# Score computation and evacuation of the two widest decay levels in the HGRN2 mixer, restricted to sub-blocks

A Trainium2 kernel in raw Bass, reviewed for correctness before it was run.

## The reference

~~~python
import jax, jax.numpy as jnp
from jax import lax
import numpy as np
D_MODEL = 1024
BATCH = 1
SEQ = 256
DEPTH = 2
DEC_BATCH = 8
DEC_SEQ = 8
PAST_LEN = 2048
PAGE_SIZE = 128
MIX_WIDTH = D_MODEL
A_WIDTH = MIX_WIDTH // 2
B_WIDTH = MIX_WIDTH - A_WIDTH
CHUNK_A = 128
A_HEADS = 4
A_HEAD_DIM = A_WIDTH // A_HEADS
B_EXPAND = 128
B_HEADS = B_WIDTH // B_EXPAND
B_DK = B_EXPAND
B_DV = B_WIDTH // B_HEADS
B_QK = B_HEADS * B_DK
CHUNK_B = 64
IN_COLS = 2 * A_WIDTH + 2 * B_QK + 2 * B_WIDTH
SPLITS = [A_WIDTH, 2 * A_WIDTH, 2 * A_WIDTH + B_QK, 2 * A_WIDTH + 2 * B_QK, 2 * A_WIDTH + 2 * B_QK + B_WIDTH]
D_FF = 2816
N_EXPERTS = 8
TOP_K = 2
N_DENSE = (DEPTH + 1) // 2
N_MOE = DEPTH // 2
ALPHA = (2.0 * DEPTH) ** 0.25
BETA = (8.0 * DEPTH) ** -0.25
LN_EPS = 1e-5
RMS_EPS = 1e-6
kernel_name = "hymba_gmlp_hgrn2_deepnorm_adaln_moe_step"
def layer_norm(x, w, b):
    xf = x.astype(jnp.float32)
    mu = jnp.mean(xf, -1, keepdims=True)
    var = jnp.mean(jnp.square(xf - mu), -1, keepdims=True)
    return ((xf - mu) * lax.rsqrt(var + LN_EPS) * w.astype(jnp.float32) + b.astype(jnp.float32)).astype(x.dtype)
def chunk_spatial_gate(u, vn, w_s, b_s):
    bsz, t_len = u.shape[:2]
    n_chunks = -(-t_len // CHUNK_A)
    pad = n_chunks * CHUNK_A - t_len
    vp = jnp.pad(vn, ((0, 0), (0, pad), (0, 0), (0, 0))).reshape(bsz, n_chunks, CHUNK_A, A_HEADS, A_HEAD_DIM)
    causal = jnp.tril(jnp.ones((CHUNK_A, CHUNK_A), bool))
    w = jnp.where(causal[None], w_s, 0)
    mixed = jnp.einsum('hts,bcshd->bcthd', w, vp) + b_s.T[None, None, :, :, None]
    mixed = mixed.reshape(bsz, n_chunks * CHUNK_A, A_HEADS, A_HEAD_DIM)[:, :t_len]
    return u * mixed
def hgrn2_chunked(q, k, logf, v, s0):
    bsz, t_len = q.shape[:2]
    c_len = CHUNK_B if t_len >= CHUNK_B else t_len
    n_chunks = -(-t_len // c_len)
    pad = n_chunks * c_len - t_len
    def prep(a):
        a = jnp.pad(a, ((0, 0), (0, pad), (0, 0), (0, 0)))
        return a.reshape(bsz, n_chunks, c_len, a.shape[2], a.shape[3]).transpose(1, 0, 3, 2, 4)
    qc, kc, gc, vc = prep(q), prep(k), prep(logf), prep(v)
    causal = jnp.tril(jnp.ones((c_len, c_len), bool))[:, :, None]
    def step(s, xs):
        qb, kb, gb, vb = xs
        bcum = jnp.cumsum(gb, axis=2)
        diff = bcum[:, :, :, None, :] - bcum[:, :, None, :, :]
        decay = jnp.exp(jnp.where(causal, diff, -jnp.inf))
        scores = jnp.einsum('bhtd,bhsd,bhtsd->bhts', qb, kb, decay)
        o = jnp.einsum('bhts,bhsv->bhtv', scores, vb) + jnp.einsum('bhtd,bhdv->bhtv', qb * jnp.exp(bcum), s)
        blast = bcum[:, :, -1:, :]
        s_new = jnp.exp(blast[:, :, 0, :])[..., None] * s + jnp.einsum('bhsd,bhsv->bhdv', kb * jnp.exp(blast - bcum), vb)
        return s_new, o
    s_fin, o = lax.scan(step, s0, (qc, kc, gc, vc))
    o = o.transpose(1, 0, 3, 2, 4).reshape(bsz, n_chunks * c_len, q.shape[2], v.shape[3])[:, :t_len]
    return o, s_fin
def token_mixer(h, s0, w_in, w_out, a_ln_w, a_ln_b, a_ws, a_bs, lb, b_norm_w):
    bsz, t_len, _ = h.shape
    proj = jnp.einsum('btd,de->bte', h, w_in)
    u, v, q, f, i, g = jnp.split(proj, SPLITS, axis=-1)
    u = jax.nn.gelu(u, approximate=False)
    vn = layer_norm(jax.nn.gelu(v, approximate=False), a_ln_w, a_ln_b)
    a_out = chunk_spatial_gate(u.reshape(bsz, t_len, A_HEADS, A_HEAD_DIM),
                               vn.reshape(bsz, t_len, A_HEADS, A_HEAD_DIM), a_ws, a_bs).reshape(bsz, t_len, A_WIDTH)
    lbh = lb.reshape(B_HEADS, B_DK)
    fg = lbh + (1.0 - lbh) * jax.nn.sigmoid(f.astype(jnp.float32).reshape(bsz, t_len, B_HEADS, B_DK))
    qq = jax.nn.silu(q.astype(jnp.float32)).reshape(bsz, t_len, B_HEADS, B_DK)
    ii = i.astype(jnp.float32).reshape(bsz, t_len, B_HEADS, B_DV)
    o, s_new = hgrn2_chunked(qq, 1.0 - fg, jnp.log(fg), ii, s0.astype(jnp.float32))
    o = o * lax.rsqrt(jnp.mean(o * o, -1, keepdims=True) + RMS_EPS) * b_norm_w.astype(jnp.float32)
    b_out = o.reshape(bsz, t_len, B_WIDTH) * jax.nn.silu(g.astype(jnp.float32))
    mix = jnp.concatenate([a_out, b_out.astype(h.dtype)], axis=-1)
    y = jnp.einsum('bte,ed->btd', mix, w_out)
    start = CHUNK_A * ((t_len - 1) // CHUNK_A)
    return y, s_new.astype(s0.dtype), vn[:, start:]
def swiglu(h, wg, wu, wd):
    return jnp.einsum('btf,fd->btd', jax.nn.silu(jnp.einsum('btd,df->btf', h, wg)) * jnp.einsum('btd,df->btf', h, wu), wd)
def moe_swiglu(h, w_router, e_gate, e_up, e_down):
    probs = jax.nn.softmax(jnp.einsum('btd,de->bte', h, w_router).astype(jnp.float32), axis=-1)
    top_v, top_i = lax.top_k(probs, TOP_K)
    top_v = top_v / jnp.sum(top_v, -1, keepdims=True)
    combine = jnp.sum(jax.nn.one_hot(top_i, N_EXPERTS, dtype=jnp.float32) * top_v[..., None], axis=-2)
    y = jnp.zeros_like(h)
    for e in range(N_EXPERTS):
        y = y + combine[..., e:e + 1].astype(h.dtype) * swiglu(h, e_gate[e], e_up[e], e_down[e])
    return y
def trunk(x, c, s_all, w_ada, b_ada, w_in, w_out, a_ln_w, a_ln_b, a_ws, a_bs, lb_all, b_norm_w,
          ln1_w, ln1_b, ln2_w, ln2_b, w_ff_gate, w_ff_up, w_ff_down, w_router, e_gate, e_up, e_down):
    c_act = jax.nn.silu(c)
    states, vrows = [], []
    for l in range(DEPTH):
        mod = jnp.einsum('bd,de->be', c_act, w_ada[l]) + b_ada[l]
        sh1, sc1, gt1, sh2, sc2, gt2 = [m[:, None, :] for m in jnp.split(mod, 6, axis=-1)]
        h = x * (1.0 + sc1) + sh1
        y, s_new, vn = token_mixer(h, s_all[l], w_in[l], w_out[l], a_ln_w[l], a_ln_b[l], a_ws[l], a_bs[l],
                                   lb_all[l], b_norm_w[l])
        x = layer_norm(ALPHA * x + gt1 * y, ln1_w[l], ln1_b[l])
        h = x * (1.0 + sc2) + sh2
        if l % 2 == 0:
            f_out = swiglu(h, w_ff_gate[l // 2], w_ff_up[l // 2], w_ff_down[l // 2])
        else:
            f_out = moe_swiglu(h, w_router[l // 2], e_gate[l // 2], e_up[l // 2], e_down[l // 2])
        x = layer_norm(ALPHA * x + gt2 * f_out, ln2_w[l], ln2_b[l])
        states.append(s_new)
        vrows.append(vn)
    return x, jnp.stack(states, axis=0), jnp.stack(vrows, axis=0)
def setup_inputs(seed: int = 0) -> dict:
    key = jax.random.key(seed)
    ks = jax.random.split(key, 32)
    def nrm(k, shape, scale):
        return jax.random.normal(k, shape, jnp.float32) * scale
    d = D_MODEL
    gate_offset = jnp.concatenate([jnp.zeros((2 * d,), jnp.float32), jnp.ones((d,), jnp.float32),
                                   jnp.zeros((2 * d,), jnp.float32), jnp.ones((d,), jnp.float32)])
    return {
        'x_prompt': nrm(ks[0], (BATCH, SEQ, d), 1.0),
        'x_sample': nrm(ks[1], (DEC_BATCH, DEC_SEQ, d), 1.0),
        'state_hgrn': nrm(ks[2], (DEPTH, DEC_BATCH, B_HEADS, B_DK, B_DV), 0.5),
        'c_prompt': nrm(ks[3], (BATCH, d), 1.0),
        'c_sample': nrm(ks[4], (DEC_BATCH, d), 1.0),
        'w_ada': nrm(ks[5], (DEPTH, d, 6 * d), 0.2 * d ** -0.5),
        'b_ada': nrm(ks[6], (DEPTH, 6 * d), 0.02) + gate_offset,
        'w_in': nrm(ks[7], (DEPTH, d, IN_COLS), d ** -0.5),
        'w_out': nrm(ks[8], (DEPTH, MIX_WIDTH, d), BETA * MIX_WIDTH ** -0.5),
        'a_ln_w': 1.0 + nrm(ks[9], (DEPTH, A_WIDTH), 0.02),
        'a_ln_b': nrm(ks[10], (DEPTH, A_WIDTH), 0.02),
        'a_ws': nrm(ks[11], (DEPTH, A_HEADS, CHUNK_A, CHUNK_A), CHUNK_A ** -0.5),
        'a_bs': 1.0 + nrm(ks[12], (DEPTH, A_HEADS, CHUNK_A), 0.02),
        'lb_logits': nrm(ks[13], (DEPTH, B_QK), 0.5),
        'b_norm_w': 1.0 + nrm(ks[14], (DEPTH, B_DV), 0.02),
        'ln1_w': 1.0 + nrm(ks[15], (DEPTH, d), 0.02),
        'ln1_b': nrm(ks[16], (DEPTH, d), 0.02),
        'ln2_w': 1.0 + nrm(ks[17], (DEPTH, d), 0.02),
        'ln2_b': nrm(ks[18], (DEPTH, d), 0.02),
        'w_ff_gate': nrm(ks[19], (N_DENSE, d, D_FF), d ** -0.5),
        'w_ff_up': nrm(ks[20], (N_DENSE, d, D_FF), d ** -0.5),
        'w_ff_down': nrm(ks[21], (N_DENSE, D_FF, d), BETA * D_FF ** -0.5),
        'w_router': nrm(ks[22], (N_MOE, d, N_EXPERTS), d ** -0.5),
        'e_gate': nrm(ks[23], (N_MOE, N_EXPERTS, d, D_FF), d ** -0.5),
        'e_up': nrm(ks[24], (N_MOE, N_EXPERTS, d, D_FF), d ** -0.5),
        'e_down': nrm(ks[25], (N_MOE, N_EXPERTS, D_FF, d), BETA * D_FF ** -0.5),
    }
def reference(x_prompt, x_sample, state_hgrn, c_prompt, c_sample, w_ada, b_ada, w_in, w_out, a_ln_w, a_ln_b,
              a_ws, a_bs, lb_logits, b_norm_w, ln1_w, ln1_b, ln2_w, ln2_b, w_ff_gate, w_ff_up, w_ff_down,
              w_router, e_gate, e_up, e_down):
    p = jax.nn.softmax(lb_logits.astype(jnp.float32), axis=0)
    lb_all = jnp.cumsum(p, axis=0) - p[0:1]
    weights = (w_ada, b_ada, w_in, w_out, a_ln_w, a_ln_b, a_ws, a_bs, lb_all, b_norm_w,
               ln1_w, ln1_b, ln2_w, ln2_b, w_ff_gate, w_ff_up, w_ff_down, w_router, e_gate, e_up, e_down)
    s_prompt0 = jnp.zeros((DEPTH, x_prompt.shape[0], B_HEADS, B_DK, B_DV), state_hgrn.dtype)
    y_prompt, state_hgrn_prompt, chunkv_prompt = trunk(x_prompt, c_prompt, s_prompt0, *weights)
    y_sample, state_hgrn_sample, chunkv_sample = trunk(x_sample, c_sample, state_hgrn, *weights)
    return (y_prompt, y_sample, state_hgrn_prompt, state_hgrn_sample, chunkv_prompt, chunkv_sample)
_drawn_inputs = setup_inputs
def setup_inputs(seed=0):
    import zlib
    import numpy as np
    out = dict(_drawn_inputs(seed))
    spreads = {}
    factors = {'a_ln_w': 8.018, 'a_ln_b': 8.204, 'a_bs': 4.836, 'b_norm_w': 6.038}
    for name, (base, spread) in spreads.items():
        noise = np.random.default_rng([zlib.crc32(name.encode()), seed]).standard_normal(out[name].shape)
        drawn = base * np.exp(spread * noise) if base else spread * noise
        out[name] = __import__('jax').numpy.asarray(drawn.astype(out[name].dtype))
    for name, factor in factors.items():
        out[name] = (out[name] * factor).astype(out[name].dtype)
    return out
~~~

## The kernel before

This version passed the check below.

Parts that the change does not touch are left out, as marked.

~~~python
from contextlib import ExitStack
import concourse.bass as bass
from concourse import mybir
ALU = mybir.AluOpType
ACT = mybir.ActivationFunctionType
AX = mybir.AxisListType
F32 = mybir.dt.float32
F32R = mybir.dt.float32r
I32 = mybir.dt.int32
P = 128
class Signal:
    def __init__(self, sem, per=1, base=0):
        self.sem, self.per, self.base = sem, per, base
    def at(self, turn, i=0):
        return turn * self.per + (self.base + i + 1)
def hybrid_trunk(nc, x_prompt, x_sample, state_hgrn, c_prompt, c_sample, w_ada, b_ada, w_in, w_out,
                 a_ln_w, a_ln_b, a_ws, a_bs, lb_logits, b_norm_w, ln1_w, ln1_b, ln2_w, ln2_b,
                 w_ff_gate, w_ff_up, w_ff_down, w_router, e_gate, e_up, e_down,
                 y_prompt, y_sample, st_prompt, st_sample, chunkv_prompt, chunkv_sample):
    D = x_prompt.shape[2]
    TP = x_prompt.shape[1]
    NB, DS = x_sample.shape[0], x_sample.shape[1]
    TS = NB * DS
    T = TP + TS
    DEPTH = w_ada.shape[0]
    KD = D // P
    H = a_ws.shape[1]
    AW = H * P
    NE = w_router.shape[2]
    DFF = w_ff_gate.shape[2]
    ALPHA = (2.0 * DEPTH) ** 0.25
    LN_EPS, RMS_EPS = 1e-5, 1e-6
    NM = 6 * KD
    NC = 1 + NB
    TILES = [(0, P), (P, P), (TP, TS)]
    NT = len(TILES)
    VTILES = [(0, 0, P), (1, P, P), (2, TP, TS)]
    H2 = [(half, t) for half in range(2) for t in range(NT)]
    OUT_BANK = (0, 1, 2, 4, 6, 5)
    POOL_OUT = (0, 1)
    CW = 256
    SLOT = KD * CW
    NFC = DFF // CW
    LEVELS = [64, 32, 16, 8, 4, 2, 1]
    NL = len(LEVELS) + 1
    DIAG, FINAL = 0, NL - 1
    assert TP == 2 * P and D == NFC * 0 + KD * P and DEPTH == 2 and DFF % CW == 0 and DS == 8
    WIN_ORDER = [6, 7, 4, 5, 8, 9, 2, 3, 0, 1, 10, 11]
    ADA_A = 2 * KD * P // CW
    NADA = 6 * D // CW
    NWIN = len(WIN_ORDER)
    NWO = D // CW
    RAW, SPL = 4, 3
    FFN_ORDER = [("gate", 0), ("up", 0)]
# ... lines 55 to 57 left out
    EB = [(c0, min(512, DFF - c0)) for c0 in range(0, DFF, 512)]
    NEB = len(EB)
    parts = [w // CW for _, w in EB]
    MOE_ORDER = []
# ... lines 62 to 73 left out
    MOE_AT = {key: i for i, key in enumerate(MOE_ORDER)}
    NR = len(MOE_ORDER)
# ... lines 76 to 79 left out
    NSPLIT = len(split_keys)
    NALL = DEPTH * NADA
    GROUPS = {(0, 3): 2, (1, 0): 2}
# ... lines 83 to 88 left out
    LATE = (6, 6, RAW)
    NEARLY = NALL - sum(LATE)
    LATE_AT = [NEARLY, NEARLY + LATE[0], NEARLY + LATE[0] + LATE[1]]
# ... lines 92 to 96 left out
    MOD_AT = 1 + min(w for (w, m), g in group_ada.items() if NADA - 1 in g)
# ... lines 98 to 114 left out
    TURNED = dict(zip(turned, (0, 1, 2, 3, 2, 3, 0, 2, 3, 0)))
# ... lines 116 to 127 left out
    RAW_USES = times[:RAW]
    MOE_RAW0 = ring
    assert NR % SPL == 0 and NR % RAW == 0 and all(w % CW == 0 for _, w in EB)
    with ExitStack() as ctx:
        def sb(name, shape, dt=F32, c=ctx):
            return c.enter_context(nc.sbuf_tensor(name, shape, dt))
        def signal(name, per=1, base=0):
            return Signal(ctx.enter_context(nc.semaphore(name)), per, base)
# ... lines 136 to 149 left out
        NV = NM + 4 * KD + H + 1
# ... lines 151 to 161 left out
        V_LB, V_BN = NM + 4 * KD, NM + 4 * KD + H
# ... lines 163 to 167 left out
        with ExitStack() as c1:
# ... lines 169 to 176 left out
            S = sb("S", [P, H, T], c=c1)
# ... lines 178 to 193 left out
            D_, Z = ze[:, 0], ze[:, 1]
# ... lines 195 to 199 left out
        with ExitStack() as c2:
# ... lines 201 to 208 left out
            G = sb("G", [P, NT, NE, P], F32R, c=c2)
# ... lines 210 to 237 left out
        with ExitStack() as c5:
# ... lines 239 to 241 left out
            GT = sb("GT", [P, T], F32R, c=c5)
        xg_hi, xg_lo = ([a[i] for a in (xg0, xg1)] for i in range(2))
        banks = ctx.enter_context(nc.psum_tensor("bank", [P, 8, 512], F32))
# ... lines 245 to 273 left out
        NEV = 4 * H + 4 * NT
# ... lines 275 to 355 left out
        NF = KD // 2
# ... lines 357 to 383 left out
        TQ = T // 4
        LN_SUM = 1.0 / (32.0 * D)
        QUARTER_SUMS, MEAN_SUMS, ROOT_ROWS = range(3)
        SUMS_COPIED, MEAN_SQUARED, ROOTED, MEAN_COPIED, ROOT_COPIED = range(5)
        VARIANCE, INVERSE = range(2)
# ... lines 389 to 407 left out
        def expert_source(e, kind, b, i):
            c0, w = EB[b]
            if kind == "down":
                return tiled(e_down[0, e])[:, c0 // P + 2 * i:c0 // P + 2 * i + 2, :]
            k0, nk = i * KD // parts[b], KD // parts[b]
            return tiled((e_gate if kind == "gate" else e_up)[0, e])[:, k0:k0 + nk, c0:c0 + w]
        def expert_slot(buf, s, kind, b):
            n = D if kind == "down" else EB[b][1]
# ... lines 416 to 472 left out
        def _(pool):
# ... lines 474 to 484 left out
            link(pool.memset(lvl_mask[:], 0.0))
            for i, h in enumerate(LEVELS):
                right = lvl_mask[:, i, :].rearrange("p (b two j) -> p b two j", two=2, j=h)[:, :, 1, :]
                nb = P // (2 * h)
# ... lines 489 to 494 left out
            link(pool.memset(keep[:, 0:TP].rearrange("p (a t) -> p a t", t=P)[:, :, 0:1], 0.0))
            link(pool.memset(keep[:, TP:T].rearrange("p (a t) -> p a t", t=DS)[:, :, 0:1], 0.0))
            link(pool.iota(col_iota[:], pattern=[[1, P]], base=0, channel_multiplier=0,
                           allow_small_or_imprecise_dtypes=True))
            link(pool.tensor_copy(rep8[:].rearrange("p (b s) -> p b s", s=DS),
                                  ident[0:DS, 0:DS].unsqueeze(1).to_broadcast([DS, NB, DS])))
            link(pool.affine_select(out=in_seq[:], in_=ones[0:TS, 0:NB], compare_op=ALU.is_ge, fill=0.0, base=0,
                                    pattern=[[-DS, NB]], channel_multiplier=1))
            link(pool.affine_select(out=in_seq[:], in_=in_seq[:], compare_op=ALU.is_ge, fill=0.0, base=DS - 1,
                                    pattern=[[DS, NB]], channel_multiplier=-1))
            link(pool.tensor_tensor(in_half[:], in_seq[:, 0:NB // 2], in_seq[:, NB // 2:NB], ALU.add))
            link(pool.affine_select(out=same_seq[:].rearrange("p (b s) -> p b s", s=DS),
                                    in_=in_seq[:].unsqueeze(2).to_broadcast([TS, NB, DS]), compare_op=ALU.is_ge,
                                    fill=0.0, base=0, pattern=[[DS, NB], [1, DS]], channel_multiplier=-1))
            link(pool.affine_select(out=lower_e[:], in_=ones[:, 0:NE * NE].rearrange("p (i j) -> p i j", j=NE),
                                    compare_op=ALU.is_ge, fill=0.0, base=-1, pattern=[[1, NE], [-1, NE]],
# ... lines 511 to 598 left out
        MOD_BEFORE = {ADA_A // 2: (0, 0), NADA // 2: (0, 1), NEARLY // 2: (1, 0), LATE_AT[2] // 2: (1, 1)}
        def scatter_bank(e, m):
            return (5, 7, 3, 4, 6)[m % 5] if e == NE - 1 else 0
        def gather_bank(p, f):
            return (0, 7, 3, 4)[f] if p == 0 else 0
        def score_rows(i, t):
            n = VTILES[t][2]
            if t == 2 and i == DIAG:
                return bank[7][0:n, 256:256 + H * n].rearrange("p (h t) -> p h t", h=H)
            return bank[3 + t][0:n, :].rearrange("p (h t) -> p h t", h=H)[:, :, 0:n]
# ... lines 609 to 611 left out
        TOP_K = 2
        MW = P + 2 * NE
        NROWS = 7 * DEPTH + 1
        HI_AHEAD = 2
# ... lines 616 to 618 left out
        def _(pe):
# ... lines 620 to 627 left out
            adas = [0]
            def ada(i, turn=True):
                w = slot_as(loaded(pe, ("ada", i)), "ada")
                p, half = divmod(i, 2)
# ... lines 632 to 634 left out
                if half == 0 and p == FREE_7 + 1 - FREE_7 % 2:
                    pe.wait_ge(ws_read.sem, ws_read.at(0, 1))
                    pe.wait_ge(P_read.sem, P_read.at(0, DIAG))
                b = bank[ada_bank(p)]
                for kk in range(KD // 2):
# ... lines 640 to 645 left out
            def ada_turn():
# ... lines 647 to 651 left out
                pe.matmul(bank[0][:, 4 * NC * c:4 * NC * (c + 1)], ada_wide, one_of_four,
                          start=True, stop=True).then_inc(ada_T.sem, 1)
                adas[0] += 1
            def ada_group(l, w, m):
# ... lines 656 to 695 left out
                    for m in range(2):
                        for kk in range(KD):
                            last = pe.matmul(bank[3 + m][:, 0:T], wl[:, kk, m * P:(m + 1) * P], act_hi[:, kk, :],
                                             start=False, stop=(kk == KD - 1))
                        last.then_inc(proj.sem, 1)
                n_proj[0] += 4
            def win(l, w):
                wh, wl = split_chunk(("win", l, WIN_ORDER[w]))
                tok = WIN_ORDER[w] // 2 in (1, 4)
                for m in range(NT if tok else 2):
                    pe.wait_ge(proj_read.sem, n_proj[0] - 1)
                    if w == 4 and m == 2:
                        pe.wait_ge(h_hi.sem, h_hi.at(l, 4))
                    b = proj_bank(n_proj[0])
                    for kk in range(KD):
                        if tok and m == 2:
                            if kk:
                                pe.matmul(b[0:TS, 0:CW], act_hi[:, kk, TP:T], wl[:, kk, :], start=False, stop=False)
                            last = pe.matmul(b[:, 0:CW], stack_r[:, kk, :], wh[:, kk, :], start=(kk == 0), stop=(kk == KD - 1))
                            if kk == 0:
                                pe.matmul(b[0:TS, 0:CW], act_hi[:, kk, TP:T], wl[:, kk, :], start=False, stop=False)
                        elif tok:
                            t0, n = TILES[m]
                            last = split_mm(b[0:n, 0:CW], act_hi[:, kk, t0:t0 + n], act_lo[:, kk, t0:t0 + n],
                                            wh[:, kk, :], wl[:, kk, :], kk == 0, kk == KD - 1, w_moves=True)
                        else:
                            cols = slice(m * P, (m + 1) * P)
                            last = split_mm(b[:, 0:T], act_hi[:, kk, :], act_lo[:, kk, :],
                                            wh[:, kk, cols], wl[:, kk, cols], kk == 0, kk == KD - 1)
                    last.then_inc(proj.sem, 1)
                    n_proj[0] += 1
                    ada_group(l, w, m)
                    if (l, w, m) == (0, NWIN - 1, 0):
                        ada_turn()
            def diagonal(l):
                pe.wait_ge(fg_ready.sem, fg_ready.at(l))
                pe.wait_ge(proj_read.sem, proj_read.at(l, 7))
                for t, t0, n in VTILES:
                    for h in range(H):
                        last = pe.matmul(score_rows(DIAG, t)[:, h, :], k[:, h, t0:t0 + n], q[:, h, t0:t0 + n],
                                         start=True, stop=True)
                last.then_inc(lvl_done.sem, 1)
            def level(l, i):
                pe.wait_ge(Z_ready.sem, Z_ready.at(l, i - 1))
                pe.wait_ge(P_read.sem, P_read.at(l, i - 1))
                for t, t0, n in VTILES[:3 if LEVELS[i - 1] < DS else 2]:
                    for h in range(H):
                        last = pe.matmul(score_rows(i, t)[:, h, :], Z[:, h, t0:t0 + n], Z[:, h, t0:t0 + n],
                                         start=True, stop=True)
                last.then_inc(lvl_done.sem, 1)
            def shift(l, i):
                pe.wait_ge(z_ready.sem, z_ready.at(l, KD * i))
                pe.matmul(sum_banks(i)[0][:, 0:T], ones[:], xT[:, 0, :], start=True, stop=True).then_inc(sh_mm.sem, 1)
            def pair_sums(l, i, m):
                sq = square_rows(i)
                a = sum_banks(i)[0]
                if m == 0:
                    pe.wait_ge(sh_ready.sem, sh_ready.at(l, i))
                x = z_ready if i else dev_ready
                pe.wait_ge(x.sem, x.at(l, KD * i + m + 1))
                pe.wait_ge(sq_ready.sem, sq_ready.at(l, KD * i + m + 1))
                first, end = m == 0, m == KD - 2
                for j in range(2):
                    pe.matmul(a[32 * j:32 * j + 32, 0:T], ones[:, 0:32], xT[:, m + j, :], start=first, stop=end)
                for j in range(2):
                    last = pe.matmul(a[64 + 32 * j:96 + 32 * j, 0:T], ones[:, 0:32], sq[(m + j) % len(sq)], start=first, stop=end)
                    last.then_inc(sq_used.sem, 1)
            def statistics(l, i):
                a, b = sum_banks(i)
                pe.wait_ge(stat_act.sem, stat_act.at(l, 5 * i + SUMS_COPIED))
                for c, rs in ((a, slice(0, 64)), (b, slice(64, 128))):
                    for j in range(4):
                        last = pe.matmul(c[32 * j:32 * j + 32, 0:TQ], ones[rs, 0:32], lnx[rs, 0, TQ * j:TQ * (j + 1)],
                                         start=True, stop=True)
                last.then_inc(stat_mm.sem, 1)
                pe.matmul(bank[3][:, 0:T], ones[0:64, :], lnx[0:64, 0, :], start=True, stop=True).then_inc(stat_mm.sem, 1)
            def spread_root(l, i):
                pe.wait_ge(stat_act.sem, stat_act.at(l, 5 * i + MEAN_COPIED))
                pe.wait_ge(stat_dve.sem, stat_dve.at(l, 2 * i + INVERSE))
                for j in range(4):
                    js = slice(32 * j, 32 * j + 32)
                    last = pe.matmul(bank[j][:, 512 - TQ:512], ones[js, :], nmean[js, 0:TQ],
                                     start=True, stop=True)
                last.then_inc(stat_mm.sem, 1)
            def keep_busy(b, n):
                one = ones[:].bitcast(F32R)
                for _ in range(n):
                    pe.matmul(b[:, 0:P], one, one, start=True, stop=True)
            def norm_end(l, i):
                n0 = LATE_AT[2 * l + i]
                for j in range(2):
                    ada(n0 + j, turn=False)
                for m in range(4 if i else KD - 2, KD, 2):
# ... lines 789 to 840 left out
            for l in range(DEPTH):
                for w in range(NWIN):
# ... lines 843 to 853 left out
                    if w == 4:
                        pe.wait_ge(ws_masked.sem, l + 1)
                        for h in range(H):
                            last = pe.matmul(bank[7][0:TS, h * TS:(h + 1) * TS], rep8[:],
                                             wsT[0:DS, h, 0:DS].unsqueeze(1).to_broadcast([DS, NB, DS]),
                                             start=True, stop=True)
                        last.then_inc(ws_T.sem, 1)
                        diagonal(l)
                    if w > 4:
                        level(l, w - 4)
                def mixing(t):
# ... lines 865 to 870 left out
                    b = bank[(6, 7, 1)[t]]
                    bias = bsr[:] if t < 2 else bsr[:, :, 0:DS].unsqueeze(2).to_broadcast([2, H, NB, DS])
                    pe.matmul(b[:, 0:H * n], ones[0:2, :].bitcast(F32R), bias, start=True, stop=False)
                    for h in range(H):
                        last = pe.matmul(b[:, h * n:(h + 1) * n], vtok[0:n, t, h * P:(h + 1) * P],
                                         wsT[:, h, :] if t < 2 else wsS[:, h, :], start=False, stop=(h == H - 1))
                    last.then_inc(mx_mm.sem, 1)
                def turn_keys(t):
                    _, t0, n = VTILES[t]
                    pe.wait_ge(kd_scaled.sem, kd_scaled.at(l))
                    pe.wait_ge(P_read.sem, P_read.at(l, NL - 1))
                    for h in range(H):
                        last = pe.transpose(bank[3 + t][0:n, h * P:(h + 1) * P], k[:, h, t0:t0 + n], ident[:])
# ... lines 884 to 893 left out
                for h in range(H):
                    hs = slice(h * P, (h + 1) * P)
                    last = pe.matmul(bank[6][:, hs], kd[:, 0, hs], itok[:, 0, hs], start=True, stop=True)
                last.then_inc(sp_mm.sem, 1)
                pe.wait_ge(mx_read.sem, mx_read.at(l, 2))
                for h in range(H):
                    hs = slice(h * P, (h + 1) * P)
                    last = pe.matmul(bank[1][:, hs], S[:, h, 0:P], itok[:, 0, hs], start=True, stop=True)
                last.then_inc(ot_mm.sem, 1)
                pe.wait_ge(sp_ready.sem, sp_ready.at(l, 0))
                pe.wait_ge(qk_ready.sem, qk_ready.at(l))
                for h in range(H):
                    hs = slice(h * P, (h + 1) * P)
                    pe.matmul(bank[2][:, hs], S[:, h, P:TP], itok[:, 1, hs], start=True, stop=False)
                    last = pe.matmul(bank[2][:, hs], q[:, h, P:TP], stp[:, h, :], start=False, stop=True)
                last.then_inc(ot_mm.sem, 1)
                pe.wait_ge(kd_ready.sem, kd_ready.at(l, 1))
                for h in range(H):
                    hs = slice(h * P, (h + 1) * P)
                    last = pe.matmul(bank[6][:, hs], kd[:, 1, hs], itok[:, 1, hs], start=True, stop=True)
                last.then_inc(sp_mm.sem, 1)
                def from_states(h):
                    hs = slice(h * P, (h + 1) * P)
                    pe.matmul(bank[5][0:TS, hs], S[0:TS, h, TP:T], itok[0:TS, 2, hs], start=True, stop=False)
                    pe.wait_ge(st_in[h].sem, 16 * (l + 1))
                    for i in range(NB):
# ... lines 920 to 926 left out
                def new_states(h, banks):
# ... lines 928 to 930 left out
                    for half in range(2):
                        ss = slice(TS // 2 * half, TS // 2 * (half + 1))
                        last = pe.matmul(banks[half][:, :], kd[ss, 2, hs], iexp[h % 2][ss].rearrange("s b v -> s (b v)"),
                                         start=True, stop=True)
                    last.then_inc(su_mm.sem, 1)
                def turn_back(t):
# ... lines 937 to 976 left out
                if l == 0:
# ... lines 978 to 990 left out
                    for kind, c in FFN_ORDER[2:]:
                        wh, wl = split_chunk((kind, 0, c))
                        if kind == "down":
# ... lines 994 to 1009 left out
                            if c == 0:
                                pe.wait_ge(x_ready.sem, x_ready.at(l, 0))
                                pe.wait_ge(d_added.sem, KD - 2)
                                pe.matmul(bank[7][:, 0:T], ones[:], xT[:, 0, :], start=True, stop=True).then_inc(sh_mm.sem, 1)
                            continue
                        done, read, b0 = (g_mm, g_read, 1) if kind == "gate" else (u_mm, a_ready, 3)
                        for m in range(2):
# ... lines 1017 to 1025 left out
            def turn_tokens(i):
# ... lines 1027 to 1029 left out
                for kk in range(4):
                    for r0, r1, t0 in rows_of[t]:
                        last = pe.matmul(bank[1 + i % 4][r0:r1, kk * P:(kk + 1) * P], hf[:, 4 * half + kk, t0:t0 + r1 - r0],
                                         ident[:], start=True, stop=True)
                last.then_inc(h2_T.sem, 1)
            for a in range(4):
# ... lines 1036 to 1045 left out
            for t in range(NT):
                for r0, r1, t0 in rows_of[t]:
                    last = pe.matmul(bank[5][r0:r1, 384 + t * NE:384 + (t + 1) * NE], lgT[:, t0:t0 + r1 - r0], ident[0:NE, 0:NE],
                                     start=True, stop=True)
            last.then_inc(rt_T.sem, 1)
            def places():
                pe.wait_ge(sel_ready.sem, 1)
                pe.wait_ge(consts.sem, 3 + DEPTH)
                for t, t0, n in VTILES:
                    for u in range(t):
                        pe.matmul(bank[6][:, t * NE:(t + 1) * NE], ones[:], sel[:, u, :], start=(u == 0), stop=False)
                    for r0, r1, _ in rows_of[t]:
                        pe.matmul(bank[6][r0:r1, t * NE:(t + 1) * NE], before[0:n, 0:r1 - r0], sel[0:n, t, :],
                                  start=(t == 0), stop=True)
                for t, t0, n in VTILES:
                    last = pe.matmul(bank[6][:, NT * NE:(NT + 1) * NE], ones[0:n, :], sel[0:n, t, :],
# ... lines 1062 to 1092 left out
            def gate_up(rd, e, kind, b, part):
# ... lines 1094 to 1105 left out
                for j in range(nk):
                    kk = part * nk + j
                    last = split_mm(out, xg_hi[e // 2 % 2][:, kk, es], xg_lo[e // 2 % 2][:, kk, es], wh[:, j, :], wl[:, j, :],
                                    kk == 0, kk == KD - 1, w_moves=True)
                last.then_inc(w_used.sem, 1)
            def turn(rd, e, b):
# ... lines 1112 to 1118 left out
            def down(rd, e, b, part):
# ... lines 1120 to 1124 left out
                for j in range(2):
                    kt = 2 * part + j
                    for half in range(2):
                        cols = slice(512 * half, 512 * half + 512)
                        last = split_mm(bank[5 + half][:, :], aT_hi[:, kt, :], aT_lo[:, kt, :], wh[:, j, cols], wl[:, j, cols],
                                        b == 0 and kt == 0, b == NEB - 1 and kt == EB[b][1] // P - 1, w_moves=True)
                last.then_inc(w_used.sem, 1)
            def last_down(rd):
# ... lines 1133 to 1135 left out
                for half in range(2):
                    cols = slice(512 * half, 512 * half + 512)
                    for j in range(2):
                        last = split_mm(bank[5 + half][:, :], aT_hi[:, j, :], aT_lo[:, j, :], wh[:, j, cols], wl[:, j, cols],
                                        False, j == 1, w_moves=True)
                    last.then_inc(*((w_used.sem, 1) if half else (y_half.sem, 1)))
            def token_map(rd, e):
# ... lines 1143 to 1150 left out
            def scatter(rd, e, m):
# ... lines 1152 to 1163 left out
                pe.matmul(b[:, 0:T], y_hi[:, m * P:(m + 1) * P], GT[:], start=True, stop=False)
                pe.matmul(b[:, 0:T], y_lo[:, m * P:(m + 1) * P], GT[:], start=False, stop=True).then_inc(sc_mm.sem, 1)
            def experts(rd):
                pe.wait_ge(G_ready.sem, G_ready.at(rd, 0))
# ... lines 1168 to 1237 left out
        def _(act):
# ... lines 1239 to 1333 left out
            for l in range(DEPTH):
# ... lines 1335 to 1340 left out
                for w in range(NWIN):
# ... lines 1342 to 1390 left out
                    if w >= 4 and w - 4 < NL - 1:
                        i = w - 4
                        n = T if LEVELS[i] < DS else TP
                        act.wait_ge(D_ready.sem, D_ready.at(l, i))
                        act.activation(D_[:, :, 0:n], D_[:, :, 0:n], ACT.Exp).then_inc(E_ready.sem, 1)
# ... lines 1396 to 1422 left out
                def keep_state(h):
                    act.wait_ge(qs_mm.sem, qs_mm.at(l, h))
                    for b in range(NB):
                        c0 = TP + (b + 1) * DS - 1
                        last = act.activation(states[h][:, b, :], states[h][:, b, :], ACT.Copy, scale=fe[:, h, c0:c0 + 1])
                    last.then_inc(st_kept.sem, 1)
# ... lines 1429 to 1582 left out
        def _(dve):
# ... lines 1584 to 1602 left out
            def per_seq(m0, n=KD):
                return modT[:, m0:m0 + n, 1:NC].unsqueeze(3).to_broadcast([P, n, NB, DS])
            def samples(ap):
                return ap.rearrange("p k (b s) -> p k b s", s=DS)
            def center(l, i, m):
                if m == 0:
# ... lines 1609 to 1691 left out
                    link(dve.tensor_tensor(shift, shift, fold[:], ALU.add))
                    ins = dve.tensor_tensor(scale, scale, w, ALU.mult)
                ins.then_inc(mod_read.sem, 1)
                dve.wait_ge(mod_read.sem, mod_read.at(l, part))
            def add_gated(m, b, gt, ready, read):
                dve.scalar_tensor_tensor(xT[:, m, 0:TP], b[:, 0:TP], modT[:, gt + m, 0:1], xT[:, m, 0:TP], ALU.mult, ALU.add)
                tmp = nmean[:, m % 2 * TS:(m % 2 + 1) * TS]
                dve.tensor_tensor(tmp.rearrange("p (b s) -> p b s", s=DS), b[:, TP:T].rearrange("p (b s) -> p b s", s=DS),
                                  modT[:, gt + m, 1:NC].unsqueeze(2).to_broadcast([P, NB, DS]), ALU.mult).then_inc(*read)
                dve.wait_ge(*ready)
                return dve.tensor_tensor(xT[:, m, TP:T], xT[:, m, TP:T], tmp, ALU.add)
            dve.wait_ge(first_T.sem, 1)
            dve.tensor_copy(cT[:, :, 0:NC], bank[3][:, 0:KD * NC].rearrange("p (k c) -> p k c", c=NC)).then_inc(first_read.sem, 1)
            for i, (t, half) in enumerate((t, half) for t in range(NT) for half in range(2)):
                t0, n = TILES[t]
                dve.wait_ge(first_T.sem, i + 2)
                dve.tensor_copy(xT[:, 4 * half:4 * half + 4, t0:t0 + n],
                                bank[1 + i % 2][:, 0:4 * n].rearrange("p (k t) -> p k t", t=n)).then_inc(first_read.sem, 1)
            dve.wait_ge(first_T.sem, 2 * NT + 2)
            link(dve.tensor_copy(vecT[:], bank[4][:, 0:DEPTH * NV].rearrange("p (l v) -> p l v", v=NV)))
            l0, l1 = vecT[:, 0, V_LB:V_LB + H], vecT[:, 1, V_LB:V_LB + H]
            link(dve.tensor_tensor(lt[:, 4, :], l0, l1, ALU.max))
            link(dve.tensor_tensor(lt[:, 0, :], l0, lt[:, 4, :], ALU.subtract))
            link(dve.tensor_tensor(lt[:, 1, :], l1, lt[:, 4, :], ALU.subtract))
            dve.tensor_scalar(lnA[:], vecT[:, :, V_LN1W:V_LN1W + 4 * KD], ALPHA, None, ALU.mult)
            lt_in = dve.tensor_copy(lt[:, 6, :], l0)
            lt_in.then_inc(vec_ready.sem, 1)
            dve.wait_ge(lt_exp.sem, 1)
            link(dve.tensor_tensor(lt[:, 5, :], lt[:, 2, :], lt[:, 3, :], ALU.add))
            link(dve.reciprocal(lt[:, 5, :], lt[:, 5, :]))
            link(dve.tensor_tensor(lt[:, 2:4, :], lt[:, 2:4, :], lt[:, 5:6, :].to_broadcast([P, 2, H]), ALU.mult))
            link(dve.tensor_tensor(lt[:, 3, :], lt[:, 2, :], lt[:, 3, :], ALU.add))
            link(dve.tensor_tensor(lbv[:, 1, 0, :], lt[:, 3, :], lt[:, 2, :], ALU.subtract))
            link(dve.tensor_tensor(lbv[:, 0, 0, :], lt[:, 2, :], lt[:, 2, :], ALU.subtract))
            link(dve.tensor_scalar(lbv[:, :, 1, :], lbv[:, :, 0, :], -1.0, 1.0, ALU.mult, ALU.add))
            for l in range(DEPTH):
                if l == 0:
                    modulation(0, 0)
                modulate(l, 0, hmix)
                base = split_index[("win", l, WIN_ORDER[0])]
                def take(i):
                    dve.wait_ge(lvl_done.sem, lvl_done.at(l, i))
                    if i:
                        dve.wait_ge(P_read.sem, P_read.at(l, i - 1))
                    small = i == DIAG or LEVELS[i - 1] < DS
                    for t, t0, n in VTILES[:3 if small else 2]:
                        mask = (ident[0:n, 0:n] if i == DIAG else lvl_mask[0:n, i - 1, 0:n]).bitcast(I32)
                        last = dve.copy_predicated(S[0:n, :, t0:t0 + n], mask.unsqueeze(1).to_broadcast([n, H, n]),
                                                   score_rows(i, t))
                    last.then_inc(P_read.sem, 1)
                for w in range(NWIN):
                    make_lo(min(base + w + 2, base + NWIN - 1))
                    if w == 0 and l == 0:
                        link(dve.tensor_scalar(xT[:], xT[:], ALPHA, None, ALU.mult))
                    if w == 1 and l:
                        modulation(l, 1)
                    if w == 2:
                        dve.wait_ge(proj_read.sem, proj_read.at(l, 3))
                        for h in range(H):
                            last = dve.tensor_scalar(fe[:, h, :], fe[:, h, :], lbv[:, l, 1, h:h + 1], lbv[:, l, 0, h:h + 1],
                                                     ALU.mult, ALU.add)
                        link(last)
                        dve.tensor_scalar(k[:], fe[:], -1.0, 1.0, ALU.mult, ALU.add).then_inc(fg_ready.sem, 1)
                    if w == 3:
                        dve.wait_ge(lf_ready.sem, lf_ready.at(l))
                        dve.wait_ge(consts.sem, 3 + l)
                        for h in range(H):
                            last = dve.tensor_tensor_scan(bc[:, h, :], keep[:], fe[:, h, :], 0.0, ALU.mult, ALU.add)
                        last.then_inc(bc_ready.sem, 1)
                        dve.wait_ge(bc_ready.sem, bc_ready.at(l))
                    if w >= 5:
                        take(w - 5)
                    if w == NWIN - 1:
                        dve.wait_ge(E_ready.sem, E_ready.at(l, FINAL))
                        dve.tensor_tensor(k[:], k[:], D_[:], ALU.mult).then_inc(kd_scaled.sem, 1)
                    if 5 <= w < 9:
                        dve.wait_ge(proj_read.sem, proj_read.at(l, 10 + NT * (w - 5)))
                        c = WIN_ORDER[w - 1]
                        rows = (vtok if c // 2 == 1 else itok)[0:TS, 2, c % 2 * CW:(c % 2 + 1) * CW]
                        dve.tensor_tensor(rows, rows, low_rows, ALU.add).then_inc(tok_sum.sem, 1)
                    if w == 5:
                        dve.wait_ge(ws_T.sem, ws_T.at(l, 1))
                        dve.tensor_tensor(wsS[:], bank[7][0:TS, 0:H * TS].rearrange("p (h t) -> p h t", h=H),
                                          same_seq[:].unsqueeze(1).to_broadcast([TS, H, TS]), ALU.mult).then_inc(ws_read.sem, 1)
                    def blocks(ap, n, hb):
                        return ap[:, :, 0:n].rearrange("p h (b j) -> p h b j", j=2 * hb)
                    if w >= 4 and w - 4 < NL - 1:
                        i = w - 4
                        hb = LEVELS[i]
                        n = T if hb < DS else TP
                        if i:
                            dve.wait_ge(Z_ready.sem, Z_ready.at(l, i - 1))
                        b4, d4 = blocks(bc, n, hb), blocks(D_, n, hb)
                        mid = b4[:, :, :, hb - 1:hb].to_broadcast([P, H, n // (2 * hb), hb])
                        dve.tensor_tensor(d4[:, :, :, 0:hb], mid, b4[:, :, :, 0:hb], ALU.subtract)
                        dve.tensor_tensor(d4[:, :, :, hb:2 * hb], b4[:, :, :, hb:2 * hb], mid, ALU.subtract).then_inc(D_ready.sem, 1)
                        if l == 0 and w == MOD_AT:
                            modulation(0, 1)
# ... lines 1790 to 1792 left out
                        dve.wait_ge(proj_read.sem, proj_read.at(l, 7))
                        e4, z4 = blocks(D_, n, hb), blocks(Z, n, hb)
                        dve.tensor_tensor(z4[:, :, :, 0:hb], e4[:, :, :, 0:hb], blocks(k, n, hb)[:, :, :, 0:hb], ALU.mult)
                        dve.tensor_tensor(z4[:, :, :, hb:2 * hb], e4[:, :, :, hb:2 * hb], blocks(q, n, hb)[:, :, :, hb:2 * hb],
                                          ALU.mult).then_inc(Z_ready.sem, 1)
                    if w == NWIN - 2:
                        dve.wait_ge(Z_ready.sem, Z_ready.at(l, NL - 2))
                        for s0, s1, j in ((0, TP, P), (TP, T, DS)):
                            B4 = bc[:, :, s0:s1].rearrange("p h (b j) -> p h b j", j=j)
                            last = dve.tensor_tensor(D_[:, :, s0:s1].rearrange("p h (b j) -> p h b j", j=j),
# ... lines 1803 to 1830 left out
                dve.memset(qs, 0.0).then_inc(qs_zero.sem, 1)
                dve.wait_ge(lvl_done.sem, lvl_done.at(l, DIAG))
                dve.tensor_tensor(q[:, :, 0:TP], q[:, :, 0:TP], fe[:, :, 0:TP], ALU.mult)
                dve.wait_ge(qs_zero.sem, l + 1)
                dve.tensor_tensor(bc[:].rearrange("p h (b x) -> p h b x", x=40)[:, :, :, 0:DS],
                                  q[:, :, TP:T].rearrange("p h (b s) -> p h b s", s=DS),
                                  fe[:, :, TP:T].rearrange("p h (b s) -> p h b s", s=DS), ALU.mult).then_inc(qk_ready.sem, 1)
                for t, t0, n in VTILES:
                    dve.wait_ge(mx_mm.sem, mx_mm.at(l, t))
# ... lines 1840 to 1932 left out
                if l == 0:
                    at = {key: split_index[(key[0], 0, key[1])] for key in FFN_ORDER}
                    def gather_down(c):
                        for m in range(KD):
                            i = KD * c + m
                            dve.wait_ge(d_mm.sem, i + 1)
                            if c < NFC - 2:
# ... lines 1940 to 1944 left out
                                ins.then_inc(d_added.sem, 1)
                                continue
                            dve.wait_ge(d_added.sem, d_added.at(c - 1, m))
                            last = add_gated(m, bank[5 + i % 3], 5 * KD, (d_read.sem, d_read.at(c - NFC + 2, m)), (d_read.sem, 1))
                            if c < NFC - 1:
                                last.then_inc(d_added.sem, 1)
                                continue
                            last.then_inc(z_ready.sem, 1)
                    def flush():
# ... lines 1954 to 2078 left out
            def scattered(rd, e, m):
                dve.wait_ge(sc_mm.sem, sc_mm.at(rd, KD * e + m))
                b = bank[scatter_bank(e, m)]
                if e == NE - 1:
                    gt = 5 * KD + m
                    dve.scalar_tensor_tensor(xT[:, m, 0:TP], b[:, 0:TP], modT[:, gt, 0:1], xT[:, m, 0:TP], ALU.mult, ALU.add)
                    dve.tensor_tensor(accT[:, m, TP:T].rearrange("p (b s) -> p b s", s=DS), b[:, TP:T].rearrange("p (b s) -> p b s", s=DS),
                                      modT[:, gt, 1:NC].unsqueeze(2).to_broadcast([P, NB, DS]), ALU.mult).then_inc(sc_read.sem, 1)
                    if m % 4 == 3:
                        ks = slice(m - 3, m + 1)
# ... lines 2089 to 2217 left out
_INS = ['x_prompt', 'x_sample', 'state_hgrn', 'c_prompt', 'c_sample', 'w_ada', 'b_ada', 'w_in', 'w_out', 'a_ln_w', 'a_ln_b',
        'a_ws', 'a_bs', 'lb_logits', 'b_norm_w', 'ln1_w', 'ln1_b', 'ln2_w', 'ln2_b', 'w_ff_gate', 'w_ff_up', 'w_ff_down',
        'w_router', 'e_gate', 'e_up', 'e_down']
_OUTS = [((1, 256, 1024), 'float32'), ((8, 8, 1024), 'float32'), ((2, 1, 4, 128, 128), 'float32'),
         ((2, 8, 4, 128, 128), 'float32'), ((2, 1, 128, 512), 'float32'), ((2, 8, 8, 512), 'float32')]
def kernel(**inputs):
# ... lines 2224 to 2229 left out
    for name in _INS:
        a = _np.ascontiguousarray(inputs[name])
        arrays[f"in_{name}_dram"] = a
        args.append(nc.dram_tensor(f"in_{name}_dram", a.shape, _mybir.dt.from_np(a.dtype), kind="ExternalInput").ap())
    for i, (shape, dtype) in enumerate(_OUTS):
        dt = _mybir.dt.from_np(_np.dtype(dtype))
        args.append(nc.dram_tensor(f"out_{i}_dram", shape, dt, kind="ExternalOutput").ap())
# ... lines 2237 to 2240 left out
~~~

## The change

At the levels with half-blocks of 64 and 32, only the product of a block's left half (keys) with its right half (queries) is ever kept. The change computes only those rectangles on the tensor engine instead of the full 128×128 product of `Z` with itself. The vector engine then evacuates them with plain `tensor_copy` instead of a predicated copy under `lvl_mask`. Narrower levels and the diagonal keep the old full product and mask.

~~~diff
--- before.py
+++ after.py
@@ -737,10 +737,16 @@
                 last.then_inc(lvl_done.sem, 1)
             def level(l, i):
                 pe.wait_ge(Z_ready.sem, Z_ready.at(l, i - 1))
                 pe.wait_ge(P_read.sem, P_read.at(l, i - 1))
-                for t, t0, n in VTILES[:3 if LEVELS[i - 1] < DS else 2]:
+                hb = LEVELS[i - 1]
+                for t, t0, n in VTILES[:3 if hb < DS else 2]:
                     for h in range(H):
+                        if hb >= 32:
+                            for k0 in range(0, n, 2 * hb):
+                                last = pe.matmul(score_rows(i, t)[k0:k0 + hb, h, k0 + hb:k0 + 2 * hb], Z[:, h, t0 + k0:t0 + k0 + hb],
+                                                 Z[:, h, t0 + k0 + hb:t0 + k0 + 2 * hb], start=True, stop=True)
+                            continue
                         last = pe.matmul(score_rows(i, t)[:, h, :], Z[:, h, t0:t0 + n], Z[:, h, t0:t0 + n],
                                          start=True, stop=True)
                 last.then_inc(lvl_done.sem, 1)
             def shift(l, i):
@@ -1733,8 +1739,16 @@
                     dve.wait_ge(lvl_done.sem, lvl_done.at(l, i))
                     if i:
                         dve.wait_ge(P_read.sem, P_read.at(l, i - 1))
                     small = i == DIAG or LEVELS[i - 1] < DS
+                    hb = 0 if i == DIAG else LEVELS[i - 1]
+                    if hb >= 32:
+                        for t, t0, n in VTILES[:2]:
+                            for k0 in range(0, n, 2 * hb):
+                                last = dve.tensor_copy(S[k0:k0 + hb, :, t0 + k0 + hb:t0 + k0 + 2 * hb],
+                                                       score_rows(i, t)[k0:k0 + hb, :, k0 + hb:k0 + 2 * hb])
+                        last.then_inc(P_read.sem, 1)
+                        return
                     for t, t0, n in VTILES[:3 if small else 2]:
                         mask = (ident[0:n, 0:n] if i == DIAG else lvl_mask[0:n, i - 1, 0:n]).bitcast(I32)
                         last = dve.copy_predicated(S[0:n, :, t0:t0 + n], mask.unsqueeze(1).to_broadcast([n, H, n]),
                                                    score_rows(i, t))
~~~

## The check

The check is the build for the chip, then a run in the instruction-level simulator with its race detector on. The run must end, and the outputs must be finite and agree with the reference within bounds. The ways it can end:

A. it passes
B. a data race: two accesses to the same memory (SBUF, PSUM or DRAM) that nothing orders, a PSUM bank conflict among them
C. a semaphore race: a wait that different increments can meet, or an increment or clear that is not ordered with a wait and can change what the wait sees
D. deadlock or hang: instructions wait on each other for ever, whether the build finds the cycle, the simulator stops, or the run times out
E. NaN or inf turns up in an output or on the way
F. wrong values: finite, but they differ from the reference by more than the check allows
G. a read of memory that was never written or still holds another tile's data, or an access out of bounds
H. the build refuses the kernel: no space, an operand or instruction that the hardware rules do not allow, or a check of the builder such as low-precision accumulation
I. the chip stops the program with an error

## The review, before the run

**Which elements are written.** `S` is indexed [source, target], since it is the stationary operand in `pe.matmul(bank[1][:, hs], S[:, h, 0:P], itok[:, 0, hs], ...)`.
- At hb=64, n=128 the only block is k0=0: rows 0:64, columns 64:128.
- At hb=32, k0 is 0 and 64: rows 0:32 × columns 32:64, and rows 64:96 × columns 96:128.
- The visible mask code sets `right` from the `two=2` view at index 1, so the target lies in the second half of each block. The source in the first half is the part the elided `affine_select` must supply.
- Inside each rectangle the mask is all ones, so `tensor_copy` writes the same set as before. The zeros of `S` above and outside stay untouched.

**Operands.** `z4[..., 0:hb]` holds exp(D)·k and `z4[..., hb:2*hb]` holds exp(D)·q. The stationary operand is the left slice [128, hb] and the moving operand is the right slice [128, hb]. The output [hb, hb] sits at rows k0 and columns k0+hb. Roles match `diagonal`, which passes `k` first and `q` second.

**Hardware rules.** Output starts are partitions 0 and 64, with M=64 or 32. `pair_sums` already writes 32-row outputs at partitions 0, 32, 64 and 96 with K=128, so column tiling at 64 has a precedent. The vector copies start at partitions 0 and 64 on both sides. They have one PSUM input, so the two-SBUF-input quadrant hazard cannot arise. `Z` is a view of `ze`, whose allocation is elided. A float32r `Z` would make the offset output less certain. However, `D_` shares that tile and carries log-decay differences, so plain fp32 is far more likely.

**PSUM bits and stale data.** Every matmul is `start=True, stop=True`, and nothing accumulates. The Trainium skill's PSUM page says a starting matmul clears bits, not data, over its bank and written quadrants. A later head or block therefore cannot damage an earlier rectangle. Four heads already shared a bank this way. The copy reads exactly the rectangles written in the same level. Level 16 onward rewrites the full tile before its predicated read, so no stale or unwritten cell is consumed.

**PE against DVE on banks 3 and 4.** `level` still waits `P_read.at(l, i - 1)` before writing, and `take` still waits `lvl_done.at(l, i)` before reading. `lvl_done` rises once, on the last matmul. That matmul may be in column tile 64 while its predecessor is in tile 0. The Trainium skill's TensorE page has matmuls completing in program order, and `statistics` already signals only on its last 32-row tile.

**Counts.** `P_read` gets one increment on either path of `take`. The new path increments before `return`, so it cannot reach the second increment. `lvl_done` also gets one. Over both layers the totals are unchanged, so waits and `at()` values still match.

**DVE ordering on `S`.** `take(1)` waits for `P_read` of the diagonal, `take(2)` waits for `take(1)`, and `take(3)` waits for `take(2)`. The two copies at hb=64 and four at hb=32 touch disjoint rows or columns, so they need no wait between them.

**Reuse of `Z`.** The union of the slices read is the same 256 columns per head as before, and the signal marking those reads done is unchanged.

**Python.** `hb` is local to `level` and to `take`, so the outer `hb = LEVELS[i]` is unaffected. `hb = 0` for DIAG avoids `LEVELS[-1]`. `last` is always bound before use. The sample tile is skipped by both `VTILES[:2]` and `hb < DS`.

**Numerics.** These are the same dot products over 128 channels. Fewer discarded products are formed.

The place deserving least trust is the offset output at `score_rows(i, t)[k0:k0 + hb, ...]` for k0=64, because the dtype of `ze` is not visible.

A 93%, B 2%, C 0.5%, D 0.5%, E 0.5%, F 1.5%, G 0.5%, H 1%, I 0.5%

Forecast: A.

## The result

The version passed the check. It also gave the right result on a Trainium2 chip.

## Which parts matter

Each of these was run through the same check:

- the change without its part at lines 741 to 743 (from `for t, t0, n in VTILES[:3 if LEVELS[i - 1] < DS else 2]:`) of the kernel before: passed the check
- the change without its part at lines 1737 to 1737 (from `for t, t0, n in VTILES[:3 if small else 2]:`) of the kernel before: passed the check

## Why

**Which elements land in `S`.** The kept elements have a source in a block's left half and a target in its right half.
- At hb=64 one rectangle per tile and head qualifies: rows 0:64, columns 64:128.
- At hb=32 there are two: rows 0:32 with columns 32:64, and rows 64:96 with columns 96:128.
- These rectangles do not overlap each other or the hb=64 rectangle, so no copy overwrites an earlier level's result.
- The matmul takes the left slice of `Z` as stationary operand and the right slice as moving operand. That gives the row and column order of `score_rows(i, t)[k0:k0 + hb, h, k0 + hb:k0 + 2 * hb]`.
- Swapping the two slices and leaving the output slice alone would have stored the transposed score (not run).

**The two halves are independent.** Both runs with one part left out passed, and they decide this point.
- With the full product kept on the tensor engine, the new `tensor_copy` reads a subset of what was written.
- With only the rectangles computed, the old `copy_predicated` spans the whole tile, including cells this level never wrote. Those cells are initialised, because `diagonal` filled all 128 rows and 512 columns of banks 3 and 4 in the same layer. The mask keeps their values out of `S`.

**Order on banks 3 and 4.** For each layer, `diagonal` runs at w=4 and `level(l, w - 4)` from w=5. On the vector engine, `take(w - 5)` handles the diagonal at w=5, hb=64 at w=6 and hb=32 at w=7.
- Before writing, the tensor engine waits on `pe.wait_ge(P_read.sem, P_read.at(l, i - 1))`.
- Before reading, the vector engine waits on `dve.wait_ge(lvl_done.sem, lvl_done.at(l, i))`.
- The new loops change how many instructions lie between these waits, but not the waits themselves.

**Counts.** `last.then_inc(lvl_done.sem, 1)` stays outside the loops, and `continue` skips only the old matmul. In `take`, the wide path does `last.then_inc(P_read.sem, 1)` and then returns. Without that `return`, the predicated copy would have added a second increment. A later `P_read` wait on the tensor engine could then have been met while a bank was still being read (not run).

**Placement and accumulation.** Output rows start at partition 0 or 64. The Trainium skill's page "TensorE: Matmul & The Clock Gate" allows column tiles at 0, 32, 64 and 96. At hb=8 the same loop would reach partition 16, which is outside that list, so the `hb >= 32` guard stays clear of it (not run). Every matmul in `level` is a group of its own with `start=True, stop=True`, so cleared written-bits cannot spoil a sum already finished in the bank.

**What the runs do not settle.** They do not show whether the change saves time. They also do not show how close the outputs come to the bounds, or the dtype of `ze`; whatever that dtype is, the build accepted the offset outputs.

## On a chip

A simulator pass leaves open whether the chip completes matmuls in different column tiles in order, since `lvl_done` is raised only on the last one. The TensorE page named under Why says that matmuls complete in program order. The run on a Trainium2 chip also gave the right result, though it does not probe that order separately.

## The review in hindsight

The forecast was right. Two steps decided it: working out the rectangles with numbers for hb=64 and hb=32, and the count that `P_read` "gets one increment on either path of `take`".

The place named as least trusted, the output at partition 64, was closed by the build and the run, not by reading.

One argument is stricter than the code needs. The review rests stale-data safety on "The copy reads exactly the rectangles written in the same level." The run without the vector part reads more than that and still passes, because `diagonal` had already written the whole of both banks and the mask discards the rest. The statement is true of the full change, so this is no error.

## What to carry to other kernels

When a full product is narrowed to the sub-blocks that are kept, write out the row and column ranges for each block size and compare them with what the old mask kept. Check that each new path still makes the same increments of every semaphore as the path it replaces. Check also that each output starts at a partition where the tensor engine may place a tile. If a reader still spans the whole tile, find the earlier write that initialised the cells no longer computed, and check that their values are discarded.
